# A change to a kernel

A Trainium2 kernel in Tile. Each change is traced through the code before it is run; then its result is given, and at the end why.

## The inputs

From the reference program:

~~~python
D_MODEL = 1024
BATCH = 1
SEQ = 2048
DEPTH = 2
N_EVEN = (DEPTH + 1) // 2
N_ODD = DEPTH // 2
DN_ALPHA = (2.0 * DEPTH) ** 0.25
DN_BETA = (8.0 * DEPTH) ** -0.25
RNN_WIDTH = D_MODEL // 2
RNN_HEADS = 8
RNN_HEAD_DIM = RNN_WIDTH // RNN_HEADS
CONV_WIDTH = 4
RG_C = 8.0
MLA_HEADS = 8
MLA_NOPE = 64
MLA_ROPE = 32
MLA_V = 64
MLA_Q_RANK = D_MODEL // 4
MLA_KV_RANK = D_MODEL // 8
MLA_WIDTH = MLA_HEADS * MLA_V
ROPE_THETA = 10000.0
Q_BLOCK = 128
AB_WIDTH = RNN_WIDTH + MLA_WIDTH
AB_IN = RNN_WIDTH + AB_WIDTH + MLA_Q_RANK + MLA_KV_RANK + MLA_ROPE
SSD_INNER = 2 * D_MODEL
SSD_HEAD_DIM = 64
SSD_HEADS = SSD_INNER // SSD_HEAD_DIM
SSD_GROUPS = 4
SSD_STATE = 128
SSD_CHUNK = 128
SSD_CONV_DIM = SSD_INNER + 2 * SSD_GROUPS * SSD_STATE
SSD_IN = SSD_INNER + SSD_CONV_DIM + SSD_HEADS
kernel_name = "hybrid_rglru_mla_ssd_deepnorm"
~~~

The reference program's inputs, by name, type and shape:

~~~text
x: float32 [1, 2048, 1024]
positions: int32 [1, 2048]
ab_w_in: float32 [1, 1024, 1952]
ab_conv_w: float32 [1, 4, 512]
ab_conv_b: float32 [1, 512]
ab_gate_a_w: float32 [1, 8, 64, 64]
ab_gate_a_b: float32 [1, 512]
ab_gate_x_w: float32 [1, 8, 64, 64]
ab_gate_x_b: float32 [1, 512]
ab_lambda: float32 [1, 512]
mla_q_norm: float32 [1, 256]
mla_kv_norm: float32 [1, 128]
mla_w_uq: float32 [1, 256, 768]
mla_w_ukv: float32 [1, 128, 1024]
ab_w_out: float32 [1, 1024, 1024]
ab_ln_g: float32 [1, 1024]
ab_ln_b: float32 [1, 1024]
ssd_w_in: float32 [1, 1024, 5152]
ssd_conv_w: float32 [1, 4, 3072]
ssd_conv_b: float32 [1, 3072]
ssd_dt_bias: float32 [1, 32]
ssd_a_log: float32 [1, 32]
ssd_d: float32 [1, 32]
ssd_norm: float32 [1, 2048]
ssd_w_out: float32 [1, 2048, 1024]
ssd_ln_g: float32 [1, 1024]
ssd_ln_b: float32 [1, 1024]
~~~

## The kernel

This version passes the check below. Parts that the changes do not touch are left out, as marked.

~~~python
import math
from contextlib import ExitStack
import concourse.bass as bass
import concourse.tile as tile
from concourse import mybir
F32 = mybir.dt.float32
F32R = mybir.dt.float32r
I32 = mybir.dt.int32
AF = mybir.ActivationFunctionType
ALU = mybir.AluOpType
AX = mybir.AxisListType
P = 128
# ... lines 13 to 17 left out
NT = SEQ // P
# ... lines 19 to 34 left out
class K:
# ... lines 36 to 39 left out
    def later(self, lag, fn):
        self.defer.append((self.unit + lag, fn))
# ... lines 42 to 60 left out
    def load_at(self, at, slot, src, lag=3, eng=None, rows=None):
# ... lines 62 to 67 left out
        def split():
            dst = self.W[:, slot] if isinstance(slot, int) else slot
            hi, lo = dst[:, 0:1024], dst[:, 1024:2048]
            if rows is not None:
                for k in range(2):
                    h, w = slice(512 * k, 512 * k + 512), rows[:, k:k + 1]
                    nc.scalar.activation(out=hi[:, h], in_=box[0][:, h], func=AF.Copy, scale=w)
                    nc.vector.scalar_tensor_tensor(out=lo[:, h], in0=box[0][:, h], scalar=w, in1=hi[:, h].bitcast(F32),
                                                   op0=ALU.mult, op1=ALU.subtract)
# ... lines 77 to 81 left out
            for k in range(2):
                h = slice(512 * k, 512 * k + 512)
                self.lo(eng[k], lo[:, h], box[0][:, h], hi[:, h])
        self.later(at + lag, split)
        if at:
            self.later(at, read)
# ... lines 88 to 90 left out
        return self.pp.tile([P, 512], F32, tag="ps", name="ps")
    def lo(self, eng, out, src, hi):
        eng.tensor_tensor(out=out, in0=src, in1=hi.bitcast(F32), op=ALU.subtract)
# ... lines 94 to 112 left out
    def run(self):
        nc, tc, A = self.nc, self.tc, self.A
        with ExitStack() as ctx:
            dp = ctx.enter_context(tc.tile_pool(name="dram", bufs=1, space=bass.MemoryType.DRAM))
# ... lines 117 to 128 left out
            D = self.D = {}
# ... lines 130 to 137 left out
            D["cs"] = dp.tile([NT, 32, P], F32, name="d_cs")
            D["tab"] = dp.tile([NCH, 4, P, 4, 5, 8], F32, name="d_tab")
            D["y1"] = dp.tile([NT, P, 16, P], F32, name="d_y1")
            self.pp = ctx.enter_context(tc.tile_pool(name="ps", bufs=8, space=bass.MemoryType.PSUM))
# ... lines 142 to 180 left out
    def layer0(self):
# ... lines 182 to 204 left out
        with ExitStack() as c2:
            self.at = c2.enter_context(tc.tile_pool(name="at", bufs=1))
# ... lines 207 to 209 left out
    def chunk_units(self, c, units, more, done=0):
        nxt = {}
        for u, fn in enumerate(units):
# ... lines 213 to 218 left out
            fn()
# ... lines 220 to 222 left out
    def phase_a1(self):
# ... lines 224 to 277 left out
        def pair(c, q):
# ... lines 279 to 282 left out
            def conv(j, ps):
# ... lines 284 to 288 left out
                nc.scalar.activation(out=o, in_=ps, func=AF.Identity, scale=w(3), bias=v0[:, V_CB + b:V_CB + b + 1])
# ... lines 290 to 294 left out
                def split():
# ... lines 296 to 299 left out
                self.later(2, split)
            def gates(j, hl):
                b = 2 * q + j
                for n, (k, vb) in enumerate((("r", V_BA), ("ig", V_BX))):
                    ps = self.psum()
                    self.mm3(ps, [((wab[:, b, n, 0], wab[:, b, n, 1]), (hl[:, 0], hl[:, 1]))])
                    nc.scalar.activation(out=T[k][:, j], in_=ps, func=AF.Sigmoid,
                                         bias=v0[:, vb + b:vb + b + 1])
# ... lines 308 to 311 left out
            def tail1():
                a, r, ig, xc = (T[k] for k in ("aa", "r", "ig", "xc"))
                for j in range(2):
                    b = 2 * q + j
                    nc.scalar.activation(out=a[:, j], in_=r[:, j], func=AF.Exp, scale=ca[:, b:b + 1])
                for j in range(2):
                    b = 2 * q + j
                    nc.scalar.activation(out=r[:, j], in_=r[:, j], func=AF.Tanh, scale=nca[:, b:b + 1])
# ... lines 320 to 361 left out
    def load_wc(self, s, at=1):
# ... lines 363 to 368 left out
        def split():
# ... lines 370 to 373 left out
        self.later(at + 2, split)
        self.later(at, read)
# ... lines 376 to 379 left out
        ps = self.psum()
        self.mm3(ps, [(self.wblk((2, 3, 6, 7)[b], kb), self.xk(c, kb)) for kb in range(KB)])
# ... lines 382 to 399 left out
    def phase_a2(self):
# ... lines 401 to 406 left out
        def table():
            posf = self.posf
            row = lambda i: self.cst[:, i:i + 32].rearrange("p (o n) -> p o n", o=1).to_broadcast([P, NT, 32])
            ang = p.tile([P, 512], F32, tag="cn", name="cn", bufs=4).rearrange("p (t n) -> p t n", n=32)
            k = p.tile([P, 512], F32, tag="cn", name="cn", bufs=4).rearrange("p (t n) -> p t n", n=32)
            v.tensor_tensor(out=ang, in0=posf.rearrange("p (t o) -> p t o", o=1).to_broadcast([P, NT, 32]), in1=row(C_FREQ),
# ... lines 413 to 431 left out
        def ctile(c, t):
# ... lines 433 to 438 left out
            def post():
# ... lines 440 to 445 left out
                nc.gpsimd.tensor_tensor(out=s[:, 0:2], in0=s[:, 2:4], in1=self.half[:, 0:1].to_broadcast([P, 2]), op=ALU.pow)
                def norm():
                    nc.scalar.activation(out=cn[:, 0:256], in_=ps[:, 0:256], func=AF.Copy, scale=s[:, 0:1])
                    nc.scalar.activation(out=cn[:, 256:384], in_=ps[:, 256:384], func=AF.Copy, scale=s[:, 1:2])
                    nc.scalar.copy(cn[:, 384:416], ps[:, 384:416])
                def turn():
# ... lines 452 to 456 left out
                    v.tensor_tensor(out=cn[:, 384:512].rearrange("p (a b) -> p a b", a=4),
                                    in0=kk[:, 0:1].to_broadcast([P, 4, 32]), in1=kk[:, 1:2].to_broadcast([P, 4, 32]), op=ALU.add)
                self.later(1, norm)
                self.later(3 if c else 5, turn)
# ... lines 461 to 476 left out
        for c in range(NCH):
            gs = [lambda b=b: gate(b, c) for b in range(4)] if c else []
            cs = [lambda t=t: ctile(c, t) for t in range(4)]
            self.chunk_units(c, gs + cs if c else [lambda: None] + cs, c + 1 < NCH, 0 if c else DONE)
            if c == 1:
                self.load_scaled(self.wkv[:, 0], self.wkv[:, 1], A["wkv"], v0[:, V_KN:V_KN + 1], 4)
    def load_scaled(self, dst_hi, dst_lo, src, g, lag):
# ... lines 484 to 486 left out
        def split():
# ... lines 488 to 490 left out
        self.later(lag, split)
# ... lines 492 to 533 left out
    def phase_qkv(self):
# ... lines 535 to 537 left out
        def factors(c):
# ... lines 539 to 542 left out
            for e in range(2):
                nc.scalar.activation(out=t[64 * e:64 * e + 64], in_=pt[0:64], func=AF.Copy, scale=SCALE)
        def qunit(h, c):
# ... lines 546 to 548 left out
            def post():
                qf = p.tile([P, 512], F32, tag="qf", name="qf", bufs=4)
                r, o = (slice(64, 128), slice(0, 64))[::1 - 2 * (h % 2)]
                nc.vector.tensor_tensor(out=qf[r], in0=ps[r], in1=T[c][r], op=ALU.mult)
                nc.scalar.activation(out=qf[o], in_=ps[o], func=AF.Copy, scale=SCALE)
# ... lines 554 to 570 left out
    def load_k(self, pr, kc, e):
        r = slice(64 * e, 64 * e + 64)
        self.nc.sync.dma_start(out=self.ring[r, 4 * e + kc, :].bitcast(F32),
                               in_=self.D["k"][pr, kc, r].bitcast(F32).rearrange("p s n -> p (s n)"))
    def attn_kv(self, i):
        kc, e = divmod(i, 2)
        r = slice(64 - 64 * e, 128 - 64 * e)
# ... lines 578 to 588 left out
    def phase_attn(self):
        nc, A, p, v = self.nc, self.A, self.at, self.nc.vector
# ... lines 591 to 596 left out
        half = lambda e: slice(64 * e, 64 * e + 64)
# ... lines 598 to 602 left out
        def scores(n, i):
# ... lines 604 to 611 left out
            def bank(kc):
# ... lines 613 to 622 left out
                if kc == c:
                    if c:
                        v.tensor_reduce(out=nm, in_=m[:, 0:c + 1], axis=AX.X, op=ALU.min)
                    for b in range(c + 1):
                        self.later(b + EL, lambda b=b: expo(b))
            def expo(b):
                if n not in prob:
                    while ready and ready[0][0] < n - 1:
                        trans()
                    prob[n] = prp.tile([P, 7424], F32, tag="pr", name="pr")
                ps, nw = banks[b]
                o = 512 * c * i + 64 * i * (i + 1) + 512 * b
                acc = m[:, 6 + b:7 + b] if c else ls[:, i:i + 1]
                nc.scalar.activation(out=prob[n][:, o:o + nw], in_=ps[:, 0:nw], func=AF.Exp, bias=nm, accum_out=acc)
                if b == c:
                    if i == 3:
                        ready.extend((n, kb) for kb in range(4 * c + 4))
                    self.later(1, total)
# ... lines 641 to 648 left out
        def trans():
# ... lines 650 to 660 left out
            w = slice(128 * i0, 512)
# ... lines 662 to 718 left out
        while ready or flow or any(d[1].__qualname__.endswith("expo") for d in self.defer):
# ... lines 720 to 740 left out
        ps = self.out0_ps = [self.psum(), self.psum()]
        for hf in range(2):
            self.out0_mm(ps[hf], 0, hf, 0, 4)
            self.tick()
        for hf in range(2):
            self.out0_mm(ps[hf], 0, hf, 4, 8)
# ... lines 747 to 750 left out
    def out0_split(self, tt):
# ... lines 752 to 754 left out
        for k, eng in enumerate((nc.vector, nc.gpsimd)):
            h = slice(512 * k, 512 * k + 512)
# ... lines 757 to 765 left out
    def phase_out0(self, p):
# ... lines 767 to 774 left out
        def unit(tt, half):
# ... lines 776 to 782 left out
            def post():
                x, s = xs[tt]
                self.residual(x, s, ps, half)
                if half:
                    self.later(1, lambda: scale(x, s))
            self.later(2, post)
            def scale(x, s):
                self.layernorm(x, s, gb)
                nc.sync.dma_start(out=D["x1"][tt * P:tt * P + P, :], in_=x)
                self.later(4, lambda: turn(x))
            def turn(x):
                c, t = divmod(tt, 4)
                st = []
                for hf in range(2):
                    pt = self.psum()
                    for j in range(4):
                        kb = 4 * hf + j
# ... lines 800 to 802 left out
                    f = self.xst[:, hf].rearrange("p (j n) -> p j n", j=4)
                    nc.scalar.copy(f, p3)
                    nc.scalar.copy(o[:, :, 0], p3)
                    self.lo(nc.gpsimd, o[:, :, 1], f, o[:, :, 0])
                    st.append(o)
                    nc.sync.dma_start(out=D["x1T"][c, :, 4 * hf:4 * hf + 4, t * 128:t * 128 + 128], in_=f)
                self.later(2, lambda: self.dt_tile(p, tt, st))
        self.dt_setup(p)
        load_x(0)
        for tt in range(NT):
            if tt + 1 < NT:
                load_x(tt + 1)
            if 0 < tt and tt + 1 < NT:
                self.later(1, lambda tt=tt: self.out0_split(tt + 1))
            if 0 < tt and tt + 3 < NT:
                self.later(2, lambda tt=tt: self.out0_load(tt + 3))
            if tt == NT - 2:
                self.load_xk(0, 0, 1)
                self.later(3, lambda: (self.split_xk(0, 0, 1), self.load_xk(0, 4, 5)))
            if tt == NT - 1:
                self.load_xk(0, 2, 3)
                self.later(1, lambda: (self.split_xk(0, 2, 3), self.load_xk(0, 6, 7)))
                self.later(2, lambda: self.split_xk(0, 4, 5))
            if tt in (9, 10):
                self.load_at(0, tt - 1, A["w1"][0, tt - 5])
            if tt == NT - 1:
                self.ssd_weights()
            for half in range(2):
                unit(tt, half)
                self.tick()
    def dt_setup(self, p):
        nc, A = self.nc, self.A
        self.wdt = p.tile([P, KB, 64], F32R, name="wdt", bufs=1)
        st = self.stp.tile([P, KB, 32], F32, tag="st", name="st")
        nc.sync.dma_start(out=st, in_=A["wdt"])
        nc.scalar.copy(self.wdt[:, :, 0:32], st)
        self.lo(nc.vector, self.wdt[:, :, 32:64], st, self.wdt[:, :, 0:32])
        self.dtv = p.tile([P, 2, 32], F32, name="dtv", bufs=1)
        nc.sync.dma_start(out=self.dtv, in_=A["dtv"].partition_broadcast(P))
        nc.scalar.activation(out=self.dtv[:, 1], in_=self.dtv[:, 1], func=AF.Exp)
    def dt_tile(self, p, tt, xt):
        nc = self.nc
        c, t = divmod(tt, 4)
        ps = self.psum()
        for kb in range(KB):
            for s in range(2):
                nc.tensor.matmul(ps[0:64, 0:128], self.wdt[:, kb], xt[kb // 4][:, kb % 4, s], start=(kb == 0 and s == 0),
                                 stop=(kb == KB - 1 and s == 1))
        if t == 0:
            self.dtr = p.tile([P, 4, 32], F32, tag="dr", name="dr")
        dr, d = self.dtr, p.tile([64, P], F32, tag="dq", name="dq")
        def post():
            nc.scalar.copy(d, ps[0:64, 0:128])
            self.later(2, turn)
        def turn():
            pt = self.psum()
            nc.tensor.transpose(pt[:, 0:64], d, self.ident[0:64, 0:64])
            def add():
                o = dr[:, t]
                nc.vector.tensor_tensor(out=o, in0=pt[:, 0:32], in1=self.dtv[:, 0], op=ALU.add)
                nc.vector.tensor_tensor(out=o, in0=o, in1=pt[:, 32:64], op=ALU.add)
                if t == 3:
                    self.dt_chunk(p, c, dr)
            self.later(1, add)
        self.later(1, post)
    def dt_chunk(self, p, c, dr):
        nc, D = self.nc, self.D
        z = p.tile([P, 5, 128], F32, tag="dz", name="dz", bufs=1)
        self.softplus(z, dr.rearrange("p t h -> p (t h)"))
        tab = p.tile([P, 4, 4, 5, 8], F32, tag="dtab", name="dtab", bufs=1)
        tcol = lambda i: tab[:, :, :, i].rearrange("p g t h -> p t g h")
        flat = lambda a: a.rearrange("p (t g h) -> p t g h", t=4, g=4)
        v = nc.vector
        adt, cs, dd, dt = z[:, 0], z[:, 1], z[:, 2], z[:, 4]
        v.tensor_copy(tcol(0), flat(dt))
        v.scalar_tensor_tensor(out=adt.rearrange("p (t h) -> p t h", h=32),
                               in0=dt.rearrange("p (t h) -> p t h", h=32), scalar=-1.0,
                               in1=self.dtv[:, 1:2].to_broadcast([P, 4, 32]), op0=ALU.mult, op1=ALU.mult)
        def sums():
            ps = self.psum()
# ... lines 883 to 889 stand in the diff
            nc.scalar.activation(out=dd, in_=dd, func=AF.Exp)
            v.tensor_tensor(out=tcol(3), in0=flat(dd), in1=flat(dt), op=ALU.mult)
        def turn():
            pt = self.psum()
            for t in range(4):
                nc.tensor.transpose(pt[0:32, t * 128:t * 128 + 128], cs[:, t * 32:t * 32 + 32], self.ident)
            ct = p.tile([32, 512], F32, tag="dct", name="dct", bufs=1)
            nc.scalar.copy(ct, pt[0:32])
            nc.sync.dma_start(out=D["cs"][4 * c:4 * c + 4].rearrange("t h n -> h t n"),
                              in_=ct.rearrange("h (t n) -> h t n", t=4))
            nc.sync.dma_start(out=D["tab"][c].rearrange("g p t k h -> p g (t k h)"),
                              in_=tab.rearrange("p g t k h -> p g (t k h)"))
        self.later(4, sums)
        self.later(6, turn)
    def wslot(self, s):
        return s if s < 4 else (8, 9, 4, 5, 6, 7)[s - 4]
    def ssd_weights(self):
        A = self.A
        for s, at in ((6, 1), (7, 1), (8, 4), (9, 5), (0, 7), (1, 8), (2, 10), (3, 11)):
            self.load_at(at, self.wslot(s), A["w1"][0, s])
    def xslot(self, kb):
        return self.ring[:, (2 + kb) % 8, :]
    def xstage(self, n, kb):
        if n and kb in (4, 5):
            return self.xst[:, kb - 4]
        return self.ring[:, 8 + kb // 2 % (3 if n else 2), kb % 2 * 512:kb % 2 * 512 + 512].bitcast(F32)
    def load_xk(self, n, *kbs):
        for kb in kbs:
            self.nc.sync.dma_start(out=self.xstage(n, kb), in_=self.D["x1T"][n % NCH, :, kb])
    def split_xk(self, n, *kbs):
        nc = self.nc
        for kb in kbs:
            t, st = self.xslot(kb), self.xstage(n, kb)
            nc.scalar.copy(t[:, 0:512], st)
            self.lo((nc.vector, nc.gpsimd)[kb == 3], t[:, 512:1024], st, t[:, 0:512])
    def phase_ssd(self, ctx):
        self.nring = 10
        nc, A, pc, D, v = self.nc, self.A, self.l1c, self.D, self.nc.vector
        cst = self.cst
        vec = pc.tile([P, 24, 5], F32, name="vec1")
        nc.sync.dma_start(out=vec, in_=A["vec1"])
        halo = pc.tile([P, 6, 3], F32, name="halo1")
        p = h = dsk = None
        blk = lambda g, s: (g * 4 + s - 6) if s >= 6 else (16 + g if s == 4 else 20 + g)
        N = 4 * NCH
        xslot, load_xk, split_xk = self.xslot, self.load_xk, self.split_xk
        zw = lambda kb, s: self.W[:, kb // 2, s * 1024 + (kb % 2) * 512:s * 1024 + (kb % 2) * 512 + 512]
        G, S = {}, {}
        def table(n):
            g, c = divmod(n, NCH)
            t = S[n]["tab"] = p.tile([P, 4, 5, 8], F32, tag="tab", name="tab", bufs=2)
            nc.sync.dma_start(out=t, in_=D["tab"][c, g])
        def conv(g, u, ps, o):
            b = blk(g, 6 + u if u < 4 else u)
            w = lambda k: vec[:, b, k:k + 1]
            nc.scalar.activation(out=o, in_=ps, func=AF.Identity, scale=w(3), bias=w(4))
            def taps():
                for k in range(3):
                    d = 3 - k
                    for dst, src in ((o[:, d:], ps[:, :512 - d]), (o[:, :d], halo[:, u, k:])):
                        v.scalar_tensor_tensor(out=dst, in0=src, scalar=w(k), in1=dst, op0=ALU.mult, op1=ALU.add)
                v.tensor_copy(halo[:, u], ps[:, 509:512])
                self.later(1, lambda: nc.scalar.activation(out=o, in_=o, func=AF.Silu))
            self.later(1, taps)
        def terms(n, s):
            for kb in range(KB):
                t = xslot(kb)
                x = t[:, 0:512], t[:, 512:1024]
                if s < 4:
                    yield tuple(a[:, s * 128:s * 128 + 128] for a in x), (zw(kb, 0), zw(kb, 1))
                else:
                    yield self.wblk(self.wslot(s), kb), x
        def post(n, s, ps):
            g, c = divmod(n, NCH)
            st = S[n]
            if s < 4:
                z = st["z", s] = p.tile([P, 512], F32, tag="z", name="z", bufs=6)
                nc.scalar.activation(out=z, in_=ps, func=AF.Silu)
            elif s >= 6:
                o = st["x", s - 6] = pc.tile([P, 512], F32, tag="xT", name="xT", bufs=7)
                conv(g, s - 6, ps, o)
            else:
                nm = "BC"[s - 4]
                o = st[nm] = pc.tile([P, 512], F32, tag=nm, name=nm, bufs=2)
                conv(g, s, ps, o)
        def pair(n, ss, mid=None, end=None):
            us = [(s, self.psum(), list(terms(n, s))) for s in ss]
            for hf in range(2):
                for s, ps, tm in us:
                    for k in range(4 * hf, 4 * hf + 4):
                        (ah, al), (bh, bl) = tm[k]
                        nc.tensor.matmul(ps, ah, bh, start=(k == 0), stop=False)
                        nc.tensor.matmul(ps, ah, bl, start=False, stop=False)
                        nc.tensor.matmul(ps, al, bh, start=False, stop=(k == KB - 1))
                    if hf and end and s == ss[-1]:
                        end()
                    if hf:
                        self.later(5 if n == 0 and s < 2 else 2, lambda s=s, ps=ps: post(n, s, ps))
                    self.tick()
                if mid and not hf:
                    mid()
        def bc(ap):
            return ap.rearrange("p (h n) -> p h n", h=8)
        hb = lambda a: a.rearrange("p (h o) -> p h o", o=1).to_broadcast([P, 8, 64])
        def step(n, j, t0):
            g, c = divmod(n, NCH)
            tt = 4 * c + j
            first, last = tt == 0, tt == NT - 1
            tok = slice(j * 128, j * 128 + 128)
            R = {}
            def prep():
                if j == 0:
                    table(n)
# ... lines 1003 to 1020 stand in the diff
                for u in range(4):
                    nc.tensor.transpose(px[:, u * 128:u * 128 + 128], st["x", u][:, tok], self.ident)
                pb = R["pb"] = self.psum()
# ... lines 1024 to 1030 stand in the diff
                    t1 = R["t1"] = p.tile([P, 512], F32, tag="t1", name="t1")
                    v.tensor_tensor(out=bc(t1), in0=bc(px), in1=hb(dd), op=ALU.mult)
                bh = R["bh"] = p.tile([P, 2, 128], F32R, tag="bh", name="bh")
                nc.scalar.copy(bh[:, 0], pb[:, 0:128])
                cbm = p.tile([P, 128], F32, tag="cbm", name="cbm")
                v.tensor_tensor(out=cbm, in0=pb[:, 128:256], in1=cst[:, C_TRI:C_TRI + 128], op=ALU.mult)
# ... lines 1037 to 1045 stand in the diff
                    self.lo(nc.gpsimd, ch[:, 1], S[n]["C"][:, tok], ch[:, 0])
                v.tensor_tensor(out=bc(xs), in0=bc(px), in1=hb(dsk[:, 8 * g:8 * g + 8]), op=ALU.mult)
            def split():
                if not last:
                    xd = R["xd"] = p.tile([P, 2, 512], F32R, tag="xd", name="xd")
                    nc.scalar.copy(xd[:, 0], R["t1"])
                    self.lo(v, xd[:, 1], R["t1"], xd[:, 0])
                    if not first:
                        nc.gpsimd.tensor_tensor(out=bc(h), in0=bc(h), in1=hb(R["t"][4]), op=ALU.mult)
            def products():
# ... lines 1056 to 1062 stand in the diff
                    hl = G["hl"]
                    po = R["po"] = self.psum()
                    self.mm3(po, [((ch[:, 0], ch[:, 1]), (hl[:, 0], hl[:, 1]))])
                if not last:
                    pst = R["pst"] = self.psum()
                    self.mm3(pst, [((bh[:, 0], bh[:, 1]), (xd[:, 0], xd[:, 1]))])
            def state():
                if first:
                    v.tensor_copy(h, R["pst"])
                elif not last:
                    v.tensor_tensor(out=h, in0=h, in1=R["pst"], op=ALU.add)
                y = R["y"] = p.tile([P, 512], F32, tag="y", name="y", bufs=2)
                if first:
                    v.tensor_tensor(out=y, in0=R["xs"], in1=R["py"], op=ALU.add)
                else:
                    v.tensor_tensor(out=bc(y), in0=bc(R["po"]), in1=hb(R["t"][2]), op=ALU.mult)
                    v.tensor_tensor(out=y, in0=y, in1=R["py"], op=ALU.add)
                    nc.gpsimd.tensor_tensor(out=y, in0=y, in1=R["xs"], op=ALU.add)
                if not last:
                    hl = G["hl"] = p.tile([P, 2, 512], F32R, tag="hl", name="hl")
                    nc.scalar.copy(hl[:, 0], h)
                    self.lo(v, hl[:, 1], h, hl[:, 0])
                nc.gpsimd.tensor_tensor(out=y, in0=y, in1=S[n]["z", j], op=ALU.mult)
# ... lines 1086 to 1092 stand in the diff
            def scale():
                nc.scalar.activation(out=R["y"], in_=R["y"], func=AF.Copy, scale=R["q"][:, 2:3])
            def back():
                y = R["y"]
                pt = R["pt"] = self.psum()
                for u in range(4):
                    nc.tensor.transpose(pt[:, u * 128:u * 128 + 128], y[:, u * 128:u * 128 + 128], self.ident)
            def store():
# ... lines 1101 to 1107 stand in the diff
            nonlocal p, h, dsk
            self.flush_of("phase_out0", "dt_")
            self.o0.close()
            p = ctx.enter_context(self.tc.tile_pool(name="l1", bufs=1))
            dsk = p.tile([P, 32], F32, name="dsk")
            nc.sync.dma_start(out=dsk, in_=A["dsk"].partition_broadcast(P))
            h = p.tile([P, 512], F32, name="h")
        def unit_order(n):
            if n == 0:
                return [4, 5, 6, 7, 8, 9, 0, 1, 2, 3]
            if n == N - 1:
                return [0, 1, 6, 7, 2, 8, 3, 4, 9, 5]
            return [4, 5, 6, 7, 8, 0, 1, 2, 3, 9] if n % NCH == 0 else [4, 5, 0, 6, 1, 7, 2, 8, 3, 9]
        split_xk(0, 6, 7)
        for n in range(N):
            g, c = divmod(n, NCH)
            S[n] = {}
            if n:
                for j in range(4):
                    step(n - 1, j, 5 + 5 * j)
            if c == NCH - 1 and g + 1 < 4:
                for s, at in ((4, 1), (5, 2), (6, 6), (7, 10), (8, 14), (0, 16), (1, 19), (2, 21), (3, 24), (9, 26)):
                    self.load_at(at, self.wslot(s), A["w1"][g + 1, s])
            if n == N - 1:
                self.out1_weights()
            if c == 0:
                self.later(4, lambda: v.memset(halo, 0.0))
            order = unit_order(n)
            for i in range(0, 10, 2):
                more, mid = n + 1 < N, None
                if i == 4:
                    if more:
                        load_xk(n + 1, 0, 1, 2, 3, 4, 5)
                    else:
                        self.out1_y(0)
                if more and i == 8:
                    mid = lambda: (split_xk(n + 1, 0, 1), load_xk(n + 1, 6, 7), split_xk(n + 1, 2, 3), open_l1() if n == 0 else None)
                if not more and i == 8:
                    mid = lambda: (self.out1_split(0), self.out1_y(1))
                pair(n, order[i:i + 2], mid, (lambda: split_xk(n + 1, 4, 5, 6, 7)) if more and i == 8 else None)
        for j in range(4):
            step(N - 1, j, 5 + SP * j)
        self.out1_first()
    def out1_weights(self):
        self.o1w = {}
        self.nw = self.core.tile([P, 16], F32, name="nw")
        self.nc.sync.dma_start(out=self.nw, in_=self.A["nw"])
        for k, (sl, at) in enumerate(((4, 5), (5, 8), (6, 9), (0, 12), (1, 13), (2, 15), (3, 16), (8, 18), (9, 19), (7, 21))):
            self.o1w[k] = self.W[:, sl]
            self.load_at(at, sl, self.A["wo1"][k], rows=self.nw[:, 2 * (k % 8):2 * (k % 8) + 2])
    def out1_y(self, i):
        if i < len(VISITS):
            self.nc.sync.dma_start(out=self.ring[:, 8:10].bitcast(F32).rearrange("p a n -> p (a n)"),
                                   in_=self.D["y1"][VISITS[i][0]].rearrange("p k n -> p (k n)"))
    def out1_split(self, i):
        nc, r = self.nc, 2 + 4 * (i % 2)
        for q in range(2):
            src, hi, lo = self.ring[:, 8 + q].bitcast(F32), self.ring[:, r + q], self.ring[:, (r + 2 + q) % 8]
            nc.scalar.copy(hi, src)
            self.lo(nc.gpsimd if q else nc.vector, lo, src, hi)
    def out1_mm(self, i, half):
        ps = self.psum()
        if half == VISITS[i][1][0] and i + 1 < len(VISITS):
            self.out1_split(i + 1)
            self.out1_y(i + 2)
        for kb in range(16):
            r = 2 + 4 * (i % 2) + kb // 8
            n0 = kb % 8 * 128
            ah, al = self.ring[:, r, n0:n0 + 128], self.ring[:, (r + 2) % 8, n0:n0 + 128]
            w = self.o1w[half * 8 + kb // 2]
            m0 = kb % 2 * 512
            bh, bl = w[:, m0:m0 + 512], w[:, 1024 + m0:1536 + m0]
            self.nc.tensor.matmul(ps, ah, bh, start=(kb == 0), stop=False)
            self.nc.tensor.matmul(ps, ah, bl, start=False, stop=False)
            self.nc.tensor.matmul(ps, al, bh, start=False, stop=(kb == 15))
            if kb % 4 == 3:
                self.tick()
        return ps
    def out1_left(self, i, pool, tag, bufs):
        nc, tt = self.nc, VISITS[i][0]
# ... lines 1188 to 1190 left out
        ps = self.out1_mm(i, 0)
# ... lines 1192 to 1198 left out
    def phase_out1(self):
        nc, A, D = self.nc, self.A, self.D
        with ExitStack() as c1:
# ... lines 1202 to 1213 left out
            def post(tt, half, ps, only):
# ... lines 1215 to 1218 left out
                if half:
                    self.later(1, lambda: scale(tt, x, s))
            def scale(tt, x, s):
# ... lines 1222 to 1225 left out
                for h in (slice(512, 1024), slice(0, 512)):
# ... lines 1227 to 1252 left out
    def layernorm(self, x, s, gb, h=slice(0, DM), eng=None):
        nc, x = self.nc, x[:, h]
        nc.vector.tensor_scalar(out=x, in0=x, scalar1=s[:, 12:13], scalar2=s[:, 15:16], op0=ALU.subtract, op1=ALU.mult)
# ... lines 1256 to 1259 left out
        for k, eng in enumerate((nc.vector, nc.gpsimd)):
            h = slice(512 * k, 512 * k + 512)
            eng.tensor_tensor(out=x[:, h], in0=x[:, h], in1=gb[:, 1, h], op=ALU.add)
    def softplus(self, z, src):
# ... lines 1264 to 1267 left out
        nc.scalar.activation(out=e, in_=t, func=AF.Exp)
# ... lines 1269 to 1349 left out
~~~

## The check

Each version is built for the chip and then run in the instruction-level simulator with its race detector on. The run must end, and the outputs must be finite and agree with the reference within bounds. A version can fail by a data race, a semaphore race, a deadlock, NaN or inf, wrong values, a read of memory that it has not written, or a refusal by the build. The simulator fills memory that was never written with NaN and refuses most reads of bytes that still belong to an earlier tile. Tile gives a tile its slot at its first write; tiles of one tag take their slots in the order in which the code first writes them, while other ready work may be reordered; a deadlock over slots is found when the kernel is built. The race detector takes semaphore waits and drains, with what follows from them, as order. Queue order serves between TensorE's matmuls and transposes, except in the row-tile case below; on another engine it does not order a compute instruction's write after an earlier compute instruction's read, whatever the distance. It also counts as data races, when nothing orders them, two engines on one PSUM bank and 32-partition quadrant, reads included; two matmuls from different row tiles of one tiling mode into one bank and quadrant; and two Pool instructions in which different Q7 cores both read or both write the same 16 partitions, the cores being counted from each operand's start partition. A wait on an engine's compute instruction covers its earlier compute instructions. Most reads of SBUF or PSUM bytes last written under another tensor's name are refused, padding included.

## Change 1, to the kernel above

~~~diff
--- before.py
+++ after.py
@@ -883,7 +883,7 @@
             nc.tensor.matmul(ps[:, 0:128], self.cst[:, C_TRI:C_TRI + 128], adt, start=True, stop=True)
             nc.tensor.matmul(ps[:, 128:256], self.cst[:, C_ONE:C_ONE + 128], adt, start=True, stop=True)
             v.tensor_copy(cs, ps[:, 0:128])
-            v.tensor_copy(tcol(1), flat(ps[:, 0:128]))
+            v.tensor_scalar(out=tcol(1), in0=flat(ps[:, 0:128]), scalar1=-1.0, scalar2=None, op0=ALU.mult)
             v.tensor_tensor(out=dd, in0=ps[:, 128:256], in1=cs, op=ALU.subtract)
             nc.scalar.activation(out=tcol(4), in_=flat(ps[:, 128:256]), func=AF.Exp)
             nc.scalar.activation(out=tcol(2), in_=flat(cs), func=AF.Exp)
@@ -1003,18 +1003,12 @@
                 R["t"] = [S[n]["tab"][:, j, i] for i in range(5)]
                 e = p.tile([P, 8, 128], F32, tag="e", name="e", bufs=2)
                 nc.sync.dma_start(out=e, in_=D["cs"][tt, 8 * g:8 * g + 8].partition_broadcast(P))
-                R["e"] = [e[:, 0:4], e[:, 4:8]]
-            def decay():
-                dt, cs, ecs, dd, cd = R["t"]
-                for hf in range(2):
-                    e = R["e"][hf]
-                    for k in range(4):
-                        hd = 4 * hf + k
-                        v.tensor_scalar(out=e[:, k], in0=e[:, k], scalar1=cs[:, hd:hd + 1], scalar2=0.0,
-                                        op0=ALU.subtract, op1=ALU.min)
+                R["e"] = e
             def expo():
-                for e in R["e"]:
-                    nc.scalar.activation(out=e, in_=e, func=AF.Exp)
+                dt, ncs, ecs, dd, cd = R["t"]
+                e = R["e"]
+                for hd in range(8):
+                    nc.scalar.activation(out=e[:, hd], in_=e[:, hd], func=AF.Exp, bias=ncs[:, hd:hd + 1])
             def turn():
                 st = S[n]
                 px = R["px"] = self.psum()
@@ -1024,7 +1018,7 @@
                 nc.tensor.transpose(pb[:, 0:128], st["B"][:, tok], self.ident)
                 nc.tensor.matmul(pb[:, 128:256], st["B"][:, tok], st["C"][:, tok], start=True, stop=True)
             def spread():
-                dt, cs, ecs, dd, cd = R["t"]
+                dt, ncs, ecs, dd, cd = R["t"]
                 px, pb = R["px"], R["pb"]
                 xs = R["xs"] = p.tile([P, 512], F32, tag="xs", name="xs")
                 if not last:
@@ -1037,9 +1031,9 @@
                 self.lo(v, bh[:, 1], pb[:, 0:128], bh[:, 0])
                 xf = R["xf"] = p.tile([P, 512], F32, tag="xf", name="xf")
                 v.tensor_tensor(out=bc(xf), in0=bc(px), in1=hb(dt), op=ALU.mult)
-                for e in R["e"]:
-                    v.tensor_tensor(out=e, in0=e, in1=cbm.rearrange("p (o n) -> p o n", o=1).to_broadcast([P, 4, 128]),
-                                    op=ALU.mult)
+                v.scalar_tensor_tensor(out=R["e"], in0=R["e"], scalar=1.0,
+                                       in1=cbm.rearrange("p (o n) -> p o n", o=1).to_broadcast([P, 8, 128]),
+                                       op0=ALU.min, op1=ALU.mult)
                 if not first:
                     ch = R["ch"] = p.tile([P, 2, 128], F32R, tag="ch", name="ch")
                     nc.scalar.copy(ch[:, 0], S[n]["C"][:, tok])
@@ -1056,7 +1050,7 @@
                 bh, ch, xd, xf, hl = (R.get(k) for k in ("bh", "ch", "xd", "xf", "hl"))
                 py = R["py"] = self.psum()
                 for k in range(8):
-                    o, e = slice(k * 64, k * 64 + 64), R["e"][k // 4][:, k % 4]
+                    o, e = slice(k * 64, k * 64 + 64), R["e"][:, k]
                     for r in (slice(0, 64), slice(64, 128)):
                         nc.tensor.matmul(py[r, o], e[:, r], xf[:, o], start=True, stop=True)
                 if not first:
@@ -1086,7 +1080,7 @@
             def norm():
                 y = R["y"]
                 q = R["q"] = p.tile([P, 4], F32, tag="q", name="q", bufs=2)
-                j2 = R["e"][0].rearrange("p k n -> p (k n)")
+                j2 = R["e"][:, 0:4].rearrange("p k n -> p (k n)")
                 nc.scalar.activation(out=j2, in_=y, func=AF.Square, accum_out=q[:, 0:1])
                 nc.gpsimd.tensor_scalar(out=q[:, 1:2], in0=q[:, 0:1], scalar1=1.0 / 512, scalar2=1e-6, op0=ALU.mult, op1=ALU.add)
                 nc.gpsimd.tensor_tensor(out=q[:, 2:3], in0=q[:, 1:2], in1=self.half[:, 0:1], op=ALU.pow)
@@ -1101,7 +1095,7 @@
                 o = p.tile([P, 512], F32, tag="yo", name="yo", bufs=2)
                 nc.scalar.copy(o, R["pt"])
                 nc.sync.dma_start(out=D["y1"][tt, :, 4 * g:4 * g + 4].rearrange("p k n -> p (k n)"), in_=o)
-            for at, fn in ((-4, prep), (-1, decay), (0, expo), (0, turn), (0, spread), (2, split), (4, products), (4, state),
+            for at, fn in ((-4, prep), (-1, expo), (0, turn), (0, spread), (2, split), (4, products), (4, state),
                            (6, norm), (8, scale), (10, back), (10, store)):
                 self.later(t0 + at, fn)
         def open_l1():
~~~

### Trace

1. Hunks in order.
 - `dt_chunk.sums`: `tcol(1)` of tile `tab` becomes the negated prefix sum, by a VectorE `tensor_scalar` from PSUM `ps[:, 0:128]`.
 - `prep`/`decay`/`expo`: `R["e"]` becomes the whole `[P, 8, 128]` tile. `decay` goes, and eight ScalarE Exps with `bias=ncs[:, hd:hd + 1]` replace two.
 - `spread`, unpack: `cs` is renamed `ncs`.
 - `spread`, multiply: two `tensor_tensor` become one `scalar_tensor_tensor` with min 1.0, then mult.
 - `products`: indexing `R["e"][:, k]`.
 - `norm`: scratch `j2` is `R["e"][:, 0:4]`.
 - Step list: `decay` is removed and `expo` moves from 0 to -1.
 No pool tag, buffer count, PSUM allocation or tile size changes.

2. Negated column. Question: does any reader of column 1 still expect the positive sum? `tab` reaches DRAM by the `D["tab"][c]` DMA, comes back in `table(n)`, and is unpacked by `R["t"] = [S[n]["tab"][:, j, i] for i in range(5)]`. Index 1 was named in `decay` and `spread`. `spread` uses only `dd` and `dt`, `state` uses `R["t"][2]`, and `split` uses `R["t"][4]`. The remaining reader is `expo`, which wants the negative. Within `sums`, `dd`, `tcol(2)` and the transposes in `turn` take `cs = z[:, 1]`, still written positive by `v.tensor_copy(cs, ps[:, 0:128])`. The signs agree.

3. Operands of that write. One fp32 PSUM input, one SBUF output, an immediate -1.0 and no second scalar. The PSUM page limits VectorE to one PSUM tensor input, which holds. The output view is partition plus t, g, h; `tcol(3)` takes the same shape from a `tensor_tensor`. It runs in the same place on the same engine as the copy it replaces, so the neighbouring ScalarE reads of `ps` meet the same producer and the same ordering by Tile. Nothing to follow here.

4. Exponent arithmetic. Per head, ScalarE computes Exp(e + ncs), the Trainium skill's ScalarE page giving `func(scale * in + bias)`. The element at partition s, column n is exp(cs[n] - cs[s]). hd = 0 touches `e[:, 0]` and `ncs[:, 0:1]`; hd = 4 touches `e[:, 4]`; hd = 7 touches `e[:, 7]` and `ncs[:, 7:8]`. Column hd belongs to head 8g + hd, and the DMA reads `D["cs"][tt, 8 * g:8 * g + 8]`, so the heads match. The bias is a `[P, 1]` fp32 SBUF operand, which this engine takes.

5. Who writes those bytes before `expo`? `prep` at t0-4 writes all of `e` by DMA. At j = 0 it also loads `tab` through `table(n)`. For j = 0, t0 = 5: prep at lag 1, expo at lag 4. For j = 3, t0 = 20: prep at 16, expo at 19. `decay` sat at the same -1 and read the same two tiles. Both are tiles under their own names, so Tile's dependency tracking orders DMA before Exp. The read is covered.

6. Slots and deadlock. `e` has bufs=2. Step j+2 prepares at 5(j+2)+1 = 5j+11, the same lag as the `norm` of step j, 5+5j+6 = 5j+11. The step j callback is registered first. The `norm` Square on `e` and the release after it are as before. With steps 5 lags apart, `expo` three lags after `prep` puts ScalarE behind a DMA that, for its slot, needs only an already emitted `norm`. The last trip spaces steps by SP, with the same offsets inside a step. No new cycle appears.

7. Races. Eight in-place Exps on ScalarE cover disjoint 128-column ranges. VectorE then reads and writes all of `e`; the same tile carries the dependency across engines. `products` reads `R["e"][:, k]` on TensorE after that. `norm` overwrites `e[:, 0:4]`, the first 512 elements per partition, after the product matmuls. Every crossing is a tracked RAW or WAR on one tile.

8. Combined multiply. `in0` is `[P, 8, 128]`; `in1` is `cbm` with a step-0 middle dimension widened to `[P, 8, 128]`. Both start at partition 0, so the quadrant hang rule of the VectorE page is not met. `dt_chunk` feeds a broadcast `in1` to the same instruction type. Each head is multiplied by the full `cbm`, as the two halves were.

9. Range. The removed code did subtract, then `op1=ALU.min` with 0.0, before Exp. Every argument was at most 0 and every Exp at most 1. Now Exp sees the raw difference. Can that exceed fp32's range, about 88.7? `adt` is -dt times the exponential of `dtv[:, 1]`, so every term is negative and `cs` falls along 128 tokens. For n < s the argument cs[n] - cs[s] is positive and reaches the sum of dt·A over as many as 127 tokens. An average of 0.70 per token is enough to overflow. With softplus(0) ≈ 0.693 and A = 1 the total is already 88.0; a head with A near 10 needs only dt ≈ 0.07.

10. Does masking hide it? `cbm` is `pb` times the triangular constant, zero for n < s. A direct inf times 0 would be NaN. The order here is min first: min(inf, 1.0) = 1, then 1 · 0 = 0. So `e` after `spread` is finite and equals the old product; for n ≥ s the argument is at most 0 up to rounding and the clamp at 1 matches exp of the clamp at 0. Final values therefore agree. The inf would live only in `e`, between the Exp and the `scalar_tensor_tensor`.

11. Would that intermediate be met? The argument covers all 128 by 128 pairs, 32 heads and 16 tiles, and one pair suffices. The drawn values of `dtv` and `wdt` are left out, so the size of dt·A is not printed. The table load adds `dtv[:, 0]` as a dt bias and exponentiates `dtv[:, 1]`, the usual form in which some heads have A well above 1. The removed clamp was the only line that bounded the argument.

12. Weighing. Sign, indices, slots, ordering and operand forms close. What is left is one hazard: Exp on the masked triangle may produce inf on the way, a moment before min removes it. If the decay sums stay under 88, or if a transient inf is tolerated, the version passes with right values, since line `op0=ALU.min, op1=ALU.mult` restores finiteness. The forecast leans to inf appearing on the way at the first `expo` of a strongly decaying head, with passing close behind because the inputs are unseen.

Verdict before the run: it produces NaN or inf (chance of passing: 42 in 100).

### Result

The version produced NaN or inf.

~~~text
NonfiniteError: dt.float32@e_11682_set+768:[[1024, 128], [1, 128]]_acted has 506 nonfinite elements, 3.08837890625%
~~~

## Trying a fix

Step 9 already found this fault. In `[[1024, 128], [1, 128]]`, offset 768 is `e[:, 6]`, the Exp of hd = 6; its 506 of 16384 elements are the 3.088 percent. The argument needs its upper bound before Exp; one VectorE instruction supplies it and keeps the bias fold.

~~~diff
--- before.py
+++ after.py
@@ -1008,4 +1008,6 @@
                 dt, ncs, ecs, dd, cd = R["t"]
                 e = R["e"]
+                v.scalar_tensor_tensor(out=e, in0=ncs.rearrange("p (h o) -> p h o", o=1).to_broadcast([P, 8, 128]),
+                                       scalar=-1.0, in1=e, op0=ALU.mult, op1=ALU.min)
                 for hd in range(8):
                     nc.scalar.activation(out=e[:, hd], in_=e[:, hd], func=AF.Exp, bias=ncs[:, hd:hd + 1])
~~~

The new instruction leaves min(cs[s], cs[n]) in `e`, so adding `ncs` gives at most 0 and Exp at most 1. Unmasked values are unchanged up to rounding. No tile is added; `tab` and `e` were both needed at this point already, and Tile orders VectorE before the in-place Exps. The new risk is the broadcast `in0`, whose shape follows `hb`, and a second fault hidden behind the first. Both look small. Chance of passing: 91 in 100.

The patched version passed the check.

The run confirms that bounding the argument removes the nonfinite values and that the broadcast `in0` builds; the patched version was not run on a chip. The patch cures the fault. It gives up part of the change: one VectorE pass over `e` again precedes the eight Exps, which wait for it. The `min` with 1.0 in `spread` is now redundant and could go. The bound could also sit in its own step between `prep` and `expo`. Neither variant was run.

## Why change 1 failed

The deciding rule comes from the message: in this check an activation's output must be finite, even where a later line would repair it. Before the change, `decay` protected these lines, since its `op0=ALU.subtract, op1=ALU.min` with 0.0 capped every argument ahead of the Exp.

By the code a chip would likely be unharmed, since the clamp precedes the multiply by zero (not run).

The trace in hindsight. Step 9 decided it, and its numbers hold: 88.7 / 127 is about 0.70, and 127 × 0.693 is about 88.0. Step 10 rightly finds the product finite after `spread`, leaving the inf only between Exp and `scalar_tensor_tensor`.

Step 11 names the wrong place: `table` only loads `tab` by DMA, while `add` in `dt_tile` adds `dtv[:, 0]` and `dt_setup` exponentiates `dtv[:, 1]`. Its point about the bound does not depend on that. It left open the size of dt·A, because the drawn inputs are left out. The result settles it: sums pass the limit. It also settles step 12's doubt, as a transient inf is not tolerated. Step 6 assumes that callbacks of one tick run in the order registered; `tick` is left out. The patched version showed no second fault.

To carry over. When a clamp moves from before an Exp to after it, make sure that the Exp's argument stays below the overflow limit of fp32, about 88.7, in every element, including those a mask later zeroes. This simulator run refused the inf at the activation's output, though a later line would have clamped it.
